# Cross-attention query projection moved from plain float32 products to split high/low float32r products, with its normalisation, buffers and synchronisation

A Trainium2 kernel in raw Bass, reviewed for correctness before it was run.

## The reference

~~~python
import jax, jax.numpy as jnp
from jax import lax
import numpy as np
D_MODEL = 1024
BATCH = 1
SEQ = 1024
DEPTH = 1
MEM_LEN = 256
D_MIX = D_MODEL
GLA_WIDTH = D_MIX // 2
GLA_HEADS = 4
GLA_DV = GLA_WIDTH // GLA_HEADS
GLA_DK = GLA_DV // 2
GLA_KEY_WIDTH = GLA_HEADS * GLA_DK
GATE_RANK = 16
GATE_TAU = 16.0
CHUNK = 64
CONV_WIDTH = D_MIX - GLA_WIDTH
CONV_KERNEL = 31
IN_SIZES = (GLA_KEY_WIDTH, GLA_KEY_WIDTH, GLA_WIDTH, GLA_WIDTH, GATE_RANK, GATE_RANK, 2 * CONV_WIDTH)
IN_WIDTH = sum(IN_SIZES)
XATTN_HEADS = 4
XATTN_DH = D_MODEL // XATTN_HEADS
N_EXPERTS = 32
TOP_K = 4
D_FF_EXPERT = D_MODEL
SWIGLU_ALPHA = 1.702
SWIGLU_LIMIT = 7.0
MOE_BLOCK = 128
RMS_EPS = 1e-6
LN_EPS = 1e-5
kernel_name = "hybrid_gla_conformer_moe_encoder"
def rms_norm(x, g):
    xf = x.astype(jnp.float32)
    y = xf * lax.rsqrt(jnp.mean(xf * xf, axis=-1, keepdims=True) + RMS_EPS)
    return (y * g.astype(jnp.float32)).astype(x.dtype)
def layer_norm(x, g, b):
    xf = x.astype(jnp.float32)
    mu = jnp.mean(xf, axis=-1, keepdims=True)
    var = jnp.mean(jnp.square(xf - mu), axis=-1, keepdims=True)
    y = (xf - mu) * lax.rsqrt(var + LN_EPS)
    return (y * g.astype(jnp.float32) + b.astype(jnp.float32)).astype(x.dtype)
def gla_direction(q, k, v, log_a, strict):
    B, H, S, dk = q.shape
    dv = v.shape[-1]
    n = S // CHUNK
    qc = q.astype(jnp.float32).reshape(B, H, n, CHUNK, dk)
    kc = k.astype(jnp.float32).reshape(B, H, n, CHUNK, dk)
    vc = v.astype(jnp.float32).reshape(B, H, n, CHUNK, dv)
    bcum = jnp.cumsum(log_a.astype(jnp.float32).reshape(B, H, n, CHUNK, dk), axis=-2)
    b_last = bcum[..., -1:, :]
    idx = jnp.arange(CHUNK)
    mask = (idx[:, None] > idx[None, :]) if strict else (idx[:, None] >= idx[None, :])
    diff = bcum[..., :, None, :] - bcum[..., None, :, :]
    decay = jnp.exp(jnp.where(mask[:, :, None], diff, -jnp.inf))
    scores = jnp.einsum('bhnid,bhnjd,bhnijd->bhnij', qc, kc, decay)
    o_intra = jnp.einsum('bhnij,bhnjv->bhniv', scores, vc)
    u = jnp.einsum('bhncd,bhncv->bhndv', kc * jnp.exp(b_last - bcum), vc)
    a_chunk = jnp.exp(b_last[..., 0, :])
    def step(state, inp):
        a, uc = inp
        return a[..., None] * state + uc, state
    init = jnp.zeros((B, H, dk, dv), jnp.float32)
    _, s_in = lax.scan(step, init, (jnp.moveaxis(a_chunk, 2, 0), jnp.moveaxis(u, 2, 0)))
    s_in = jnp.moveaxis(s_in, 0, 2)
    o_inter = jnp.einsum('bhncd,bhndv->bhncv', qc * jnp.exp(bcum), s_in)
    return (o_intra + o_inter).reshape(B, H, S, dv)
def gla_group(q, k, v, r, gf, gb, w2_f, b_f, w2_b, b_b, norm_g):
    B, S, _ = q.shape
    def heads(t, d):
        return t.reshape(B, S, GLA_HEADS, d).transpose(0, 2, 1, 3)
    qh = heads(q, GLA_DK) * (GLA_DK ** -0.5)
    kh = heads(k, GLA_DK)
    vh = heads(v, GLA_DV)
    la_f = heads(jax.nn.log_sigmoid((gf @ w2_f + b_f).astype(jnp.float32)) / GATE_TAU, GLA_DK)
    la_b = heads(jax.nn.log_sigmoid((gb @ w2_b + b_b).astype(jnp.float32)) / GATE_TAU, GLA_DK)
    flip = lambda t: t[:, :, ::-1]
    o_f = gla_direction(qh, kh, vh, la_f, strict=False)
    o_b = flip(gla_direction(flip(qh), flip(kh), flip(vh), flip(la_b), strict=True))
    o = rms_norm(o_f + o_b, norm_g)
    o = o.transpose(0, 2, 1, 3).reshape(B, S, GLA_WIDTH)
    return (o * jax.nn.silu(r.astype(jnp.float32))).astype(q.dtype)
def conv_group(glu_in, conv_w, conv_b, ln_g, ln_b):
    a, g = jnp.split(glu_in, 2, axis=-1)
    u = a * jax.nn.sigmoid(g)
    pad = (CONV_KERNEL - 1) // 2
    y = lax.conv_general_dilated(
        u, conv_w[:, None, :].astype(u.dtype), window_strides=(1,), padding=[(pad, pad)],
        dimension_numbers=('NWC', 'WIO', 'NWC'), feature_group_count=CONV_WIDTH) + conv_b
    return jax.nn.silu(layer_norm(y, ln_g, ln_b))
def memory_cross_attention(h, m, wq, wk, wv, wo):
    B, S, _ = h.shape
    M = m.shape[1]
    q = (h @ wq).reshape(B, S, XATTN_HEADS, XATTN_DH)
    k = (m @ wk).reshape(B, M, XATTN_HEADS, XATTN_DH)
    v = (m @ wv).reshape(B, M, XATTN_HEADS, XATTN_DH)
    s = jnp.einsum('bqhd,bkhd->bhqk', q, k).astype(jnp.float32) * (XATTN_DH ** -0.5)
    p = jax.nn.softmax(s, axis=-1).astype(v.dtype)
    o = jnp.einsum('bhqk,bkhd->bqhd', p, v).reshape(B, S, D_MODEL)
    return o @ wo
def moe_ffn(h, router_w, router_b, w_up, b_up, w_down, b_down):
    B, S, D = h.shape
    T = B * S
    ht = h.reshape(T, D)
    logits = (ht @ router_w + router_b).astype(jnp.float32)
    top_vals, top_idx = lax.top_k(logits, TOP_K)
    gates = jax.nn.softmax(top_vals, axis=-1)
    A = T * TOP_K
    flat_e = top_idx.reshape(A)
    flat_tok = jnp.arange(A, dtype=jnp.int32) // TOP_K
    order = jnp.argsort(flat_e, stable=True)
    sorted_e = flat_e[order]
    sorted_tok = flat_tok[order]
    counts = jnp.bincount(flat_e, length=N_EXPERTS)
    padded = ((counts + MOE_BLOCK - 1) // MOE_BLOCK) * MOE_BLOCK
    starts = jnp.cumsum(counts) - counts
    pends = jnp.cumsum(padded)
    pstarts = pends - padded
    rank = jnp.arange(A, dtype=jnp.int32) - starts[sorted_e]
    dest = pstarts[sorted_e] + rank
    n_blocks = (A + N_EXPERTS * (MOE_BLOCK - 1) + MOE_BLOCK - 1) // MOE_BLOCK
    n_rows = n_blocks * MOE_BLOCK
    xs = jnp.zeros((n_rows, D), ht.dtype).at[dest].set(ht[sorted_tok])
    block_start = jnp.arange(n_blocks, dtype=pends.dtype) * MOE_BLOCK
    block_e = jnp.clip(jnp.searchsorted(pends, block_start, side='right'), 0, N_EXPERTS - 1)
    def expert_block(args):
        xb, e = args
        gu = xb @ w_up[e] + b_up[e]
        x_glu = jnp.minimum(gu[:, :D_FF_EXPERT], SWIGLU_LIMIT)
        x_lin = jnp.clip(gu[:, D_FF_EXPERT:], -SWIGLU_LIMIT, SWIGLU_LIMIT)
        hid = x_glu * jax.nn.sigmoid(SWIGLU_ALPHA * x_glu) * (x_lin + 1)
        return hid @ w_down[e] + b_down[e]
    ys = lax.map(expert_block, (xs.reshape(n_blocks, MOE_BLOCK, D), block_e)).reshape(n_rows, D)
    w_sorted = gates.reshape(A)[order].astype(ys.dtype)
    out = jax.ops.segment_sum(ys[dest] * w_sorted[:, None], sorted_tok, num_segments=T)
    return out.reshape(B, S, D).astype(h.dtype)
def setup_inputs(seed: int = 0) -> dict:
    key = jax.random.key(seed)
    ks = jax.random.split(key, 32)
    f32 = jnp.float32
    nrm = lambda k, shape, s: jax.random.normal(k, shape, f32) * s
    L = DEPTH
    return {
        "x": nrm(ks[0], (BATCH, SEQ, D_MODEL), 1.0),
        "mem": nrm(ks[1], (BATCH, MEM_LEN, D_MODEL), 1.0),
        "norm_mix_g": 1.0 + nrm(ks[2], (L, D_MODEL), 0.02),
        "w_in": nrm(ks[3], (L, D_MODEL, IN_WIDTH), D_MODEL ** -0.5),
        "gate_w2_fwd": nrm(ks[4], (L, GATE_RANK, GLA_KEY_WIDTH), GATE_RANK ** -0.5),
        "gate_b_fwd": nrm(ks[5], (L, GLA_KEY_WIDTH), 0.1),
        "gate_w2_bwd": nrm(ks[6], (L, GATE_RANK, GLA_KEY_WIDTH), GATE_RANK ** -0.5),
        "gate_b_bwd": nrm(ks[7], (L, GLA_KEY_WIDTH), 0.1),
        "gla_norm_g": 1.0 + nrm(ks[8], (L, GLA_DV), 0.02),
        "conv_w": nrm(ks[9], (L, CONV_KERNEL, CONV_WIDTH), CONV_KERNEL ** -0.5),
        "conv_b": nrm(ks[10], (L, CONV_WIDTH), 0.02),
        "conv_ln_g": 1.0 + nrm(ks[11], (L, CONV_WIDTH), 0.02),
        "conv_ln_b": nrm(ks[12], (L, CONV_WIDTH), 0.02),
        "w_out": nrm(ks[13], (L, D_MIX, D_MODEL), D_MIX ** -0.5),
        "norm_xattn_g": 1.0 + nrm(ks[14], (L, D_MODEL), 0.02),
        "norm_mem_g": 1.0 + nrm(ks[15], (L, D_MODEL), 0.02),
        "xattn_wq": nrm(ks[16], (L, D_MODEL, D_MODEL), D_MODEL ** -0.5),
        "xattn_wk": nrm(ks[17], (L, D_MODEL, D_MODEL), D_MODEL ** -0.5),
        "xattn_wv": nrm(ks[18], (L, D_MODEL, D_MODEL), D_MODEL ** -0.5),
        "xattn_wo": nrm(ks[19], (L, D_MODEL, D_MODEL), D_MODEL ** -0.5),
        "norm_ffn_g": 1.0 + nrm(ks[20], (L, D_MODEL), 0.02),
        "router_w": nrm(ks[21], (L, D_MODEL, N_EXPERTS), D_MODEL ** -0.5),
        "router_b": nrm(ks[22], (L, N_EXPERTS), 0.01),
        "exp_w_up": nrm(ks[23], (L, N_EXPERTS, D_MODEL, 2 * D_FF_EXPERT), D_MODEL ** -0.5),
        "exp_b_up": nrm(ks[24], (L, N_EXPERTS, 2 * D_FF_EXPERT), 0.02),
        "exp_w_down": nrm(ks[25], (L, N_EXPERTS, D_FF_EXPERT, D_MODEL), D_FF_EXPERT ** -0.5),
        "exp_b_down": nrm(ks[26], (L, N_EXPERTS, D_MODEL), 0.02),
        "final_norm_g": 1.0 + nrm(ks[27], (D_MODEL,), 0.02),
    }
def reference(x, mem, norm_mix_g, w_in, gate_w2_fwd, gate_b_fwd, gate_w2_bwd, gate_b_bwd,
              gla_norm_g, conv_w, conv_b, conv_ln_g, conv_ln_b, w_out, norm_xattn_g,
              norm_mem_g, xattn_wq, xattn_wk, xattn_wv, xattn_wo, norm_ffn_g, router_w,
              router_b, exp_w_up, exp_b_up, exp_w_down, exp_b_down, final_norm_g):
    splits = []
    off = 0
    for size in IN_SIZES[:-1]:
        off += size
        splits.append(off)
    for l in range(DEPTH):
        h = rms_norm(x, norm_mix_g[l])
        q, k, v, r, gf, gb, glu = jnp.split(h @ w_in[l], splits, axis=-1)
        a_out = gla_group(q, k, v, r, gf, gb, gate_w2_fwd[l], gate_b_fwd[l],
                          gate_w2_bwd[l], gate_b_bwd[l], gla_norm_g[l])
        b_out = conv_group(glu, conv_w[l], conv_b[l], conv_ln_g[l], conv_ln_b[l])
        x = x + (jnp.concatenate([a_out, b_out], axis=-1) @ w_out[l]).astype(x.dtype)
        h = rms_norm(x, norm_xattn_g[l])
        m = rms_norm(mem, norm_mem_g[l])
        x = x + memory_cross_attention(h, m, xattn_wq[l], xattn_wk[l], xattn_wv[l],
                                       xattn_wo[l]).astype(x.dtype)
        h = rms_norm(x, norm_ffn_g[l])
        x = x + moe_ffn(h, router_w[l], router_b[l], exp_w_up[l], exp_b_up[l],
                        exp_w_down[l], exp_b_down[l]).astype(x.dtype)
    return rms_norm(x, final_norm_g)
_drawn_inputs = setup_inputs
def setup_inputs(seed=0):
    import zlib
    import numpy as np
    out = dict(_drawn_inputs(seed))
    spreads = {}
    factors = {'norm_xattn_g': 4.807,
     'norm_mem_g': 3.534,
     'exp_b_up': 5.799,
     'exp_b_down': 17.812,
     'final_norm_g': 9.719,
     'norm_ffn_g': 3.727,
     'router_b': 6.42}
    for name, (base, spread) in spreads.items():
        noise = np.random.default_rng([zlib.crc32(name.encode()), seed]).standard_normal(out[name].shape)
        drawn = base * np.exp(spread * noise) if base else spread * noise
        out[name] = __import__('jax').numpy.asarray(drawn.astype(out[name].dtype))
    for name, factor in factors.items():
        out[name] = (out[name] * factor).astype(out[name].dtype)
    return out
~~~

## The kernel before

This version passed the check below.

Parts that the change does not touch are left out, as marked.

~~~python
from contextlib import ExitStack
import concourse.bass as bass
from concourse import mybir
F = mybir.dt.float32
FR = mybir.dt.float32r
BF = mybir.dt.bfloat16
I32 = mybir.dt.int32
U32 = mybir.dt.uint32
U8 = mybir.dt.uint8
ALU = mybir.AluOpType
ACT = mybir.ActivationFunctionType
X = mybir.AxisListType.X
P = 128
S = 1024
D = 1024
KT = D // P
TT = S // P
MT = 2
GH, GDV, GDK = 4, 128, 64
GK = GH * GDK
GW = GH * GDV
CW_ = 512
CT = CW_ // P
TAPS = 31
PAD = TAPS // 2
RANK = 16
TAU = 16.0
XH = 4
XDH = D // XH
E = 32
TOPK = 4
FF = 1024
ALPHA, LIMIT = 1.702, 7.0
RMS_EPS, LN_EPS = 1e-6, 1e-5
# ... lines 35 to 38 left out
NBLK = (S * TOPK + E * (P - 1) + P - 1) // P
NB = 66
NVIS = (S * TOPK + E * (2 * P - 1)) // (2 * P)
NV = NVIS + 3
RT_M, RT_GD = 9, 17
LEVELS = [64, 32, 16, 8, 4, 2, 1]
KIB = 1024
BASE = 16512
def build(nc, A):
    with ExitStack() as ctx:
        def sb(name, shape, dt, kib):
            return nc.alloc_sbuf_tensor_at(name, shape, dt, offset=BASE + int(kib * KIB))
        def sem(name):
            return ctx.enter_context(nc.semaphore(name))
        arena = ctx.enter_context(nc.sbuf_tensor("arena", [P, 212800], U8))
        assert arena is not None
        PS = ctx.enter_context(nc.psum_tensor("PS", [P, 8, 512], F))
        NR = 4
# ... lines 57 to 59 left out
        EX = sb("EX", [P, 2, S], F, 48)
        KQ = sb("KQ", [P, 2, S], F, 56)
        KQ2 = sb("KQ2", [P, 2, S], F, 120)
        KEt = sb("KEt", [P, 4, 512], F, 48)
        SR = sb("SR", [P, TT, GW], F, 157)
        xres = sb("xres", [P, TT, D], F, 64)
        qT = sb("qT", [P, 2, S], F, 64)
        kT = sb("kT", [P, 2, S], F, 72)
        v_tm = sb("v_tm", [P, TT, GW], F, 80)
        r_tm = sb("r_tm", [P, TT, GW], F, 96)
        UW = S + 2 * PAD
        u_pad = sb("u_pad", [P, CT, UW], F, 112)
        qxT = sb("qxT", [P, KT, S], F, 149)
        mT = sb("mT", [P, KT, MT * P], F, 173)
        sig = sb("sig", [P, S], F, 129)
        yT = sb("yT", [P, CT, S], F, 133)
        mem_tm = sb("mem_tm", [P, MT, D], F, 133)
        Bf = sb("Bf", [P, S], F, 149)
        Rb = sb("Rb", [P, S], F, 153)
        Ssc = sb("Ssc", [P, 2, TT, P], F, 157)
        ST = sb("ST", [P, 2, TT, P], F, 165)
        aT = sb("aT", [P, CT, S], F, 149)
        kx = sb("kx", [P, KT, MT * P], F, 181)
        vx = sb("vx", [P, MT, D], F, 112)
        XN = sb("XN", [P, 2, D], F, 189)
        gT = sb("gT", [2 * RANK, S], F, 189)
        pr = sb("pr", [P, 2, MT * P], F, 130)
        pT = sb("pT", [P, 2, MT, S], F, 133)
        oxH = sb("oxH", [P, KT, S], FR, 32)
        oxL = sb("oxL", [P, KT, S], FR, 149)
        woH = [sb(f"woH{i}", [P, KT, 256], FR, 96 + 16 * i) for i in range(2)]
        woL = [sb(f"woL{i}", [P, KT, 256], FR, 104 + 16 * i) for i in range(2)]
        ident = sb("ident", [P, P], F, 197)
        ones = sb("ones", [P, P], F, 197.5)
        before = sb("before", [P, P], F, 198)
        masks = sb("masks", [P, 7, P], U8, 198.5)
        W2 = sb("W2", [2 * RANK, 2, GK], F, 199.5)
        PV = sb("PV", [P, 64], F, 201.5)
        CWT = sb("CWT", [P, TAPS * CT], F, 201.75)
        ngb = sb("ngb", [P, GDV], F, 202.25)
        st8 = sb("st8", [P, 4, 32], F, 202.75)
        TTd = sb("TTd", [P, 2, 2, TT], F, 203.25)
        smx = sb("smx", [P, 4, 4], F, 203.4375)
        xor = sb("xor", [P, P], I32, 203.5)
        mtmp = sb("mtmp", [P, P], F, 204)
        PVr = sb("PVr", [64, P], F, 204.5)
        CWr = sb("CWr", [TAPS * CT, P], F, 205)
        pid = sb("pid", [P, 8], F, 205.5)
        iot = sb("iot", [P, P], F, 206)
        h3T = sb("h3T", [P, 2, KT, P], F, 96)
        rw = sb("rw", [P, KT, E], F, 104)
        h3 = sb("h3", [P, TT, D], F, 32)
        rbb = sb("rbb", [P, E], F, 105)
        LG = sb("LG", [P, TT, E], F, 106)
        MX = sb("MX", [P, TT, 8], F, 107)
        IX = sb("IX", [P, TT, 8], U32, 107.25)
        IXf = sb("IXf", [P, TT, 8], F, 107.5)
        gsum = sb("gsum", [P, 2, TT], F, 107.75)
        OH = sb("OH", [P, TT, TOPK, E], F, 108)
        M = sb("M", [P, TT, E], F, 112)
# ... lines 120 to 126 left out
        GD = sb("GD", [P, TT, E], F, 132)
        GDT = sb("GDT", [E, S], F, 133)
# ... lines 129 to 138 left out
        TM = sb("TM", [P, NB], U32, 199)
        EB = sb("EB", [P, NV], F, 199.375)
        VT = sb("VT", [P, 3, NV], I32, 199.625)
# ... lines 142 to 145 left out
        SEL = sb("SEL", [P, P], BF, 200.75)
        vt = sb("vt", [P, 4, NV], F, 201)
        NRAW, NSPL = 4, 4
# ... lines 149 to 165 left out
        h3_dram = nc.dram_tensor("h3_scratch", (S, D), F, kind="Internal").ap()
        ys_dram = nc.dram_tensor("ys_scratch", ((NBLK + 1) * P, D), F, kind="Internal").ap()
# ... lines 168 to 171 left out
        s_pvt = sem("vectors_transposed")
        s_pvc = sem("vectors_ready")
        s_ring = [sem(f"chunk_loaded{i}") for i in range(NR)]
        s_xld = [sem(f"x_loaded{i}") for i in range(4)]
        norms = {}
        for n in ("m", "x", "y", "z"):
            norms[n] = {k: sem(f"norm_{n}_{k}") for k in
                        ("stats_by_scalar", "stats_by_vector", "scaled", "turned") + ("drained",) * (n != "z")}
        norms["m"]["loaded"] = sem("memory_loaded")
        s_mm = {k: sem(f"{k}_product") for k in ("mem", "in", "out", "q", "o")}
        s_dr = {k: sem(f"{k}_drained") for k in ("mem", "in", "out", "q", "o")}
        s_pad = sem("margins_zeroed")
        s_u = sem("glu_ready")
        s_cv = sem("conv_tap")
        s_lnp, s_lna, s_lnv = sem("ln_by_tensor"), sem("ln_by_scalar"), sem("ln_by_vector")
        s_z, s_zabs, s_zln, s_zmin, s_la, s_scan, s_tot, s_rb, s_dec = (
            sem(n) for n in ("gate_product", "gate_abs", "gate_softplus", "gate_min", "log_decay", "scanned",
                             "totals", "suffix_ready", "window_decay"))
        s_sub, s_ex, s_kq, s_gram, s_sel = (
            sem(n) for n in ("exponent_ready", "decay_ready", "decayed_kq", "gram_product", "scores_selected"))
        s_ket, s_kev, s_U, s_st, s_st0, s_op, s_oe = (
            sem(n) for n in ("k_turned", "k_token_major", "window_update", "state_ready", "state_zero", "gla_product",
                             "gla_drained"))
        s_axl, s_woh, s_wol, s_bld = (sem(n) for n in ("xout_lo", "wo_hi", "wo_lo", "expert_biases_loaded"))
        s_sr, s_osq = sem("r_sigmoid"), sem("o_squares")
        s_ov, s_oa, s_at, s_ae = (sem(n) for n in ("o_norm_by_vector", "o_norm_by_scalar", "a_turned", "a_ready"))
        s_sc, s_sv, s_pe, s_pt, s_pc, s_av, s_ax = (
            sem(n) for n in ("xscores", "softmax_by_vector", "xprob", "xprob_turned", "xprob_T", "xvalue", "xout"))
        s_xre = sem("x_reloaded_and_rows_filled")
        s_out = [sem(f"out_stored{i}") for i in range(2)]
        s_rpar, s_ffg, s_h3s = sem("router_loaded"), sem("final_gain_loaded"), sem("h3_stored")
        s_h3e, s_lgp, s_lg, s_top, s_rt = (sem(n) for n in ("h3_turned_out", "logit_product", "logits", "top8", "routing_step"))
        s_gx, s_rk, s_rg, s_oh, s_tm, s_gdt, s_gde, s_bd, s_bdr = (
            sem(n) for n in ("gate_exp", "rank_product", "r_gated", "row_onehot", "token_map_product",
                             "gates_turned", "gates_turned_out", "bias_down_product", "bias_down_added"))
        s_bup, s_tab, s_rmi = sem("bias_parts"), sem("tables_ready"), sem("partition_ids")
        s_raw = [sem(f"expert_chunk_loaded{i}") for i in range(NRAW)]
        s_whi, s_wlv, s_wlp, s_wmm = (sem(n) for n in ("chunk_hi", "chunk_lo_by_vector", "chunk_lo_by_pool",
                                                       "chunk_multiplied"))
        s_idx, s_xsl, s_xt, s_xhi, s_xlo = (sem(n) for n in ("index_column", "tokens_gathered", "tokens_turned",
                                                             "tokens_hi", "tokens_lo"))
        s_bsel, s_g, s_upr, s_sg, s_hid, s_ht, s_hhi, s_hlo = (
            sem(n) for n in ("bias_selector", "glu_clamped", "up_banks_read", "expert_sigmoid", "hidden", "hidden_turned", "hidden_hi", "hidden_lo"))
        s_yev, s_yst = sem("rows_drained"), sem("rows_stored")
        s_yg = [sem(f"rows_gathered{i}") for i in range(8)]
        s_ac, s_fa, s_fv, s_fo = (sem(n) for n in ("row_added", "final_by_scalar", "final_by_vector",
                                                   "final_scaled"))
        w_in, w_out = A["w_in"][0], A["w_out"][0]
        wq, wk, wv, wo = (A[f"xattn_w{c}"][0] for c in "qkvo")
# ... lines 221 to 232 left out
        GX, GM, GA, ZB, CB, LG_, LB = 0, 8, 16, 24, 28, 32, 36
        NPV = 40
        def bank_groups(n, width=512):
            return PS[:, n % 8, 0:width]
        w_up, w_dn = A["exp_w_up"][0], A["exp_w_down"][0]
        UPCOL = [0, FF, 512, FF + 512]
# ... lines 239 to 251 left out
        def _(sp):
            sp.dma_start(mem_tm[:], mem_in).then_inc(norms["m"]["loaded"], 16)
            for i in range(4):
                sp.dma_start(xres[:, 2 * i:2 * i + 2, :], x_in[:, 2 * i:2 * i + 2, :]).then_inc(s_xld[i], 16)
            for g, (w, c0) in enumerate(chunks):
                if g >= NR:
                    sp.wait_ge(s_mm[used[g - NR][0]], used[g - NR][1])
                sp.dma_start(ring[:, g % NR], w[:, c0:c0 + 256].rearrange("(k p) n -> p k n", p=P)
                             ).then_inc(s_ring[g % NR], 16)
                if g == 18 + NR:
                    sp.wait_ge(s_const, 1)
# ... lines 263 to 265 left out
                    sp.wait_ge(s_oe, 2 * 16)
                    sp.dma_start(xres[:], x_in).then_inc(s_xre, 16)
            for t in range(TT):
                sp.wait_ge(norms["z"]["scaled"], t + 1)
                sp.dma_start(h3_dram[P * t:P * (t + 1), :], h3[:, t, :]).then_inc(s_h3s, 16)
            def load_chunk(t, c, e_up, e_dn, fresh=False):
                if not fresh:
                    wait_lo(sp, t, c - NRAW)
# ... lines 274 to 300 left out
            wait_lo(sp, used_ + 1, 0)
            sp.dma_start(fgb[:], A["final_norm_g"].partition_broadcast(P)).then_inc(s_ffg, 16)
            for t in range(TT):
                sp.wait_ge(s_fo, t + 1)
# ... lines 305 to 308 left out
        def _(pool):
# ... lines 310 to 325 left out
            for c in range(CT):
                pool.wait_ge(s_dr["in"], 2 + 8 * (c // 2) + 4 + 2 * (c % 2 + 1))
                uc = u_pad[:, c, PAD:PAD + S]
                nc.gpsimd.tensor_tensor(uc, uc, sig[:], ALU.mult).then_inc(s_u, 1)
            pool.wait_ge(s_sr, 2 * TT)
            pool.wait_ge(s_dr["in"], 58)
            pool.wait_ge(s_par, 12 * 16)
            nc.gpsimd.tensor_tensor(r_tm[:], r_tm[:], SR[:], ALU.mult).then_inc(s_rg, 1)
            pool.wait_ge(s_rg, 1)
            rg = r_tm[:].rearrange("p w (h c) -> p (w h) c", h=GH)
            nc.gpsimd.tensor_tensor(rg, rg, ngb[:].unsqueeze(1).broadcast_to([P, TT * GH, GDV]), ALU.mult
                                    ).then_inc(s_rg, 1)
            pool.wait_ge(s_mm["o"], 32)
            nc.gpsimd.memset(onesb[:], 1.0).then_inc(s_rmi, 1)
            nc.gpsimd.tensor_copy(beforeb[:], before[:]).then_inc(s_rmi, 1)
# ... lines 341 to 406 left out
        def _(act):
# ... lines 408 to 414 left out
            act.dma_start(CWr[:], A["conv_w"][0].rearrange("j (c p) -> (j c) p", p=P)).then_inc(s_par, 16)
            act.dma_start(ngb[:], A["gla_norm_g"][0].partition_broadcast(P)).then_inc(s_par, 16)
            def norm_stats(n, src, tiles):
                N = norms[n]
                for t in range(tiles):
# ... lines 420 to 423 left out
                    elif n == "y":
                        act.wait_ge(s_dr["out"], 24 + t + 1)
                    else:
                        act.wait_ge(s_dr["o"], 24 + t + 1)
                    if t:
                        act.wait_ge(N["stats_by_scalar"], t)
                    nc.scalar.activation(sig[:], src[:, t, :], ACT.Square,
                                         accum_out=st8[:, 0, t:t + 1]).then_inc(N["stats_by_scalar"], 1)
                act.wait_ge(N["stats_by_vector"], 1)
                nc.scalar.activation(st8[:, 2, 0:tiles], st8[:, 1, 0:tiles], ACT.Sqrt).then_inc(N["stats_by_scalar"], 1)
            norm_stats("m", mem_tm, MT)
            act.wait_ge(norms["m"]["stats_by_vector"], 2)
            act.wait_ge(norms["m"]["scaled"], MT)
            norm_stats("x", xres, TT)
            def drain(seg, n):
                act.wait_ge(s_mm[seg], n + 1)
                return s_dr[seg]
            def drain_memory(groups):
                for n in groups:
                    d = drain("mem", n)
                    dst = kx[:, n, :] if n < 8 else vx[:, n % 2, 256 * ((n - 8) // 2):256 * ((n - 8) // 2 + 1)]
                    nc.scalar.copy(dst, PS[:, 4 + n % 4, 0:256]).then_inc(d, 1)
            n = 0
            for th in range(2):
                d = drain("in", n)
                if n == 0:
                    act.wait_ge(norms["x"]["turned"], 2 * TT)
                nc.scalar.copy(gT[:, 512 * th:512 * (th + 1)], PS[0:2 * RANK, n % 8, :]).then_inc(d, 1)
                n += 1
            for c2 in range(2):
                for ft in range(2):
                    for th in range(2):
                        d = drain("in", n)
                        nc.scalar.copy(u_pad[:, 2 * c2 + ft, PAD + 512 * th:PAD + 512 * (th + 1)],
                                       bank_groups(n)).then_inc(d, 1)
                        n += 1
                for ft in range(2):
# ... lines 461 to 468 left out
            for dst, sc in ((qT, GDK ** -0.5), (kT, 1.0)):
                for ft in range(2):
                    for th in range(2):
                        d = drain("in", n)
                        if n == 18:
                            act.wait_ge(norms["x"]["scaled"], TT)
                        nc.scalar.mul(dst[:, ft, 512 * th:512 * (th + 1)], bank_groups(n), sc).then_inc(d, 1)
                        n += 1
            for dst in (v_tm, r_tm):
                for c2 in range(2):
                    for t in range(TT):
                        d = drain("in", n)
                        cols = slice(256 * c2, 256 * (c2 + 1))
                        if dst is r_tm:
                            nc.scalar.activation(SR[:, t, cols], bank_groups(n, 256), ACT.Sigmoid).then_inc(s_sr, 1)
                        nc.scalar.copy(dst[:, t, cols], bank_groups(n, 256)).then_inc(d, 1)
                        n += 1
            for c in range(CT):
                act.wait_ge(s_lnv, 2 * (c + 1))
                if c == 0:
                    act.wait_ge(s_mm["in"], 58)
                nc.scalar.activation(o_gla[:, 2 * c:2 * c + 2, :], yT[:, c, :].rearrange("p (a b) -> p a b", a=2),
                                     ACT.Square).then_inc(s_lna, 1)
# ... lines 492 to 503 left out
            for p in range(2):
# ... lines 505 to 516 left out
                for l in range(8):
                    act.wait_ge(s_sub, 8 * p + l + 1)
                    nc.scalar.activation(EX[:], EX[:], ACT.Exp, scale=1.0 / TAU).then_inc(s_ex, 1)
                    if l == 0:
                        drain_memory(range(8 * p + 4, 8 * p + 8))
                    if l == 7:
                        for b in range(4):
                            act.wait_ge(s_ket, 4 * p + b + 1)
                            nc.scalar.copy(KEt[:, b, :], PS[:, b, :]).then_inc(s_kev, 1)
                act.wait_ge(s_U, 14 * (p + 1))
                nc.scalar.activation(EX[:, 0, :], Bf[:], ACT.Exp, scale=1.0 / TAU)
                nc.scalar.activation(EX[:, 1, :], Rb[:], ACT.Exp, scale=1.0 / TAU).then_inc(s_ex, 1)
                for n in range(16):
                    act.wait_ge(s_op, 16 * p + n + 1)
                    w, hh = n // 2, n % 2
                    h = 2 * p + hh
                    nc.scalar.activation(sig[:, P * (n % 8):P * (n % 8 + 1)], PS[:, n % 4, 0:P], ACT.Square,
                                         accum_out=st8[:, 0, GH * w + h:GH * w + h + 1]).then_inc(s_osq, 1)
                    nc.scalar.copy(o_gla[:, w, GDV * h:GDV * (h + 1)], PS[:, n % 4, 0:P]).then_inc(s_oe, 1)
            act.wait_ge(s_ov, 1)
            nc.scalar.activation(st8[:, 2, :], st8[:, 1, :], ACT.Sqrt).then_inc(s_oa, 1)
            for b in range(2):
                for c in range(CT):
                    n = 2 * c + b
                    act.wait_ge(s_at, CT * b + c + 1)
                    nc.scalar.copy(aT[:, c, 512 * b:512 * (b + 1)], PS[:, n, :]).then_inc(s_ae, 1)
            norm_stats("y", xres, TT)
            for n in range(16):
                d = drain("q", n)
                nc.scalar.copy(qxT[:, n // 2, 512 * (n % 2):512 * (n % 2 + 1)], bank_groups(n)).then_inc(d, 1)
            def xprob_drain(h, t):
                i = TT * h + t
                act.wait_ge(s_pt, i + 1)
                nc.scalar.copy(pT[:, h % 2, :, P * t:P * (t + 1)],
                               PS[:, 2 + i % 2, 0:256].rearrange("p (m c) -> p m c", m=MT)).then_inc(s_pc, 1)
            g_o = len(chunks) - 4
            def split_wo(c):
                act.wait_ge(s_ring[(g_o + c) % NR], 16 * ((g_o + c) // NR + 1))
                if c >= 2:
                    act.wait_ge(s_mm["o"], TT * (c - 1))
                nc.scalar.copy(woH[c % 2][:], ring[:, (g_o + c) % NR]).then_inc(s_woh, 1)
            split_wo(0)
            for h in range(XH):
                for t in range(TT):
                    n = TT * h + t
                    act.wait_ge(s_sv, 4 * n + 2)
                    if n >= 2:
                        act.wait_ge(s_pt, n - 1)
                    nc.scalar.activation(pr[:, n % 2, :], PS[:, n % 2, 0:256], ACT.Exp, bias=smx[:, n % 4, 1:2],
                                         scale=XDH ** -0.5, accum_out=smx[:, n % 4, 2:3]).then_inc(s_pe, 1)
                    if t >= 1:
                        xprob_drain(h, t - 1)
                xprob_drain(h, TT - 1)
                for b in range(4):
                    m = 4 * h + b
# ... lines 572 to 574 left out
            for c in range(1, 4):
                split_wo(c)
            act.wait_ge(s_mm["o"], 24)
            act.dma_start(gfb[:], A["norm_ffn_g"][0].partition_broadcast(P)).then_inc(s_rpar, 16)
            act.dma_start(rw[:], A["router_w"][0].rearrange("(k p) e -> p k e", p=P)).then_inc(s_rpar, 16)
            act.dma_start(rbb[:], A["router_b"][0].partition_broadcast(P)).then_inc(s_rpar, 16)
            norm_stats("z", xres, TT)
            act.wait_ge(s_mm["o"], 32)
            act.dma_start(bdn[:], A["exp_b_down"][0]).then_inc(s_bld, 16)
            for i in range(3):
                act.dma_start(bstage[E * i:E * (i + 1), :], A["exp_b_up"][0]).then_inc(s_bld, 16)
            for t in range(TT):
                for b in range(2):
                    act.wait_ge(norms["z"]["turned"], 2 * t + b + 1)
                    if t >= 2:
                        act.wait_ge(s_lgp, t - 1)
# ... lines 591 to 594 left out
            for b in range(2):
                act.wait_ge(s_gdt, b + 1)
                nc.scalar.copy(GDT[:, 512 * b:512 * (b + 1)], PS[0:E, b, :]).then_inc(s_gde, 1)
            def split_hi(t, c, first=False):
                wait_raw(act, t, c)
                if not first:
                    wait_multiplied(act, t, c - NSPL)
                nc.scalar.copy(whi[:, chunk_slot(c, NSPL), :], raw[:, chunk_slot(c, NRAW), :]).then_inc(s_whi, 1)
            def two_blocks(t):
                return act.value_load(VT[0:1, 2, bass.ds(t, 1)], min_val=0, max_val=1)
            def turned_hi(turned, t, hi, blocks, done):
                act.wait_ge(turned, t + 1)
                for b in range(blocks):
                    for i in range(2):
# ... lines 609 to 647 left out
            used_ = act.value_load(usedb[0:1, 0:1], min_val=1, max_val=NVIS)
            nc.scalar.copy(smx[:, 0, 0:1], st8[:, 0, 0:1]).then_inc(s_yev, 1)
            nc.scalar.copy(smx[:, 0, 1:2], st8[:, 0, 0:1]).then_inc(s_yev, 1)
            tokens_hi(0)
            both0 = two_blocks(0)
# ... lines 653 to 693 left out
        def _(dve):
# ... lines 695 to 706 left out
            def norm_scale(n, src, tiles, g, dst):
                N = norms[n]
# ... lines 709 to 763 left out
            dve.wait_ge(s_lna, 5)
            nc.vector.reciprocal(sig[:], sig[:]).then_inc(s_lnv, 1)
            dve.wait_ge(s_lnv, 11)
            for c in range(CT):
# ... lines 768 to 774 left out
            for p in range(2):
# ... lines 776 to 785 left out
                dve.wait_ge(s_zln, 2 * (p + 1))
                nc.vector.tensor_tensor(EX[:], EX[:], KQ[:], ALU.subtract).then_inc(s_la, 1)
                dve.wait_ge(s_la, p + 1)
                for d, dst in ((0, Bf), (1, Rb)):
# ... lines 790 to 800 left out
                dve.wait_ge(s_tot, 2 * (p + 1))
                nc.vector.tensor_tensor(Rb[:], EX[:, 1, :], Rb[:], ALU.subtract).then_inc(s_rb, 1)
                dve.wait_ge(s_rb, 2 * p + 1)
                tot = lambda d: TTd[:, 0, d, :].unsqueeze(2).broadcast_to([P, TT, P])
                nc.vector.tensor_tensor(wins(Rb[:]), wins(Rb[:]), tot(1), ALU.add).then_inc(s_rb, 1)
                dve.wait_ge(s_rb, 2 * p + 2)
                def exponents(l):
# ... lines 808 to 811 left out
                    B_, R_, K_, Q_ = v3(Bf[:]), v3(Rb[:]), v3(EX[:, 0, :]), v3(EX[:, 1, :])
                    nc.vector.tensor_tensor(K_[:, :, 0, :], bref, B_[:, :, 0, :], ALU.subtract)
                    nc.vector.tensor_tensor(K_[:, :, 1, :], rref, R_[:, :, 1, :], ALU.subtract)
                    nc.vector.tensor_tensor(Q_[:, :, 0, :], R_[:, :, 0, :], rref, ALU.subtract)
                    nc.vector.tensor_tensor(Q_[:, :, 1, :], B_[:, :, 1, :], bref, ALU.subtract).then_inc(s_sub, 1)
                def select(l):
                    for b in range(4):
                        hh, half = b // 2, b % 2
                        L = 8 * p + l
# ... lines 821 to 833 left out
                for l in range(7):
# ... lines 835 to 843 left out
                    else:
                        nc.vector.tensor_tensor(wins(EX[:, 0, :]), tot(0), wins(Bf[:]), ALU.subtract)
                        nc.vector.tensor_tensor(wins(EX[:, 1, :]), tot(1), wins(Rb[:]),
                                                ALU.subtract).then_inc(s_sub, 1)
                    select(l)
                dve.wait_ge(s_ex, 9 * p + 8)
# ... lines 850 to 875 left out
            nc.vector.tensor_scalar(st8[:, 1, :], st8[:, 0, :], 1.0 / GDV, RMS_EPS, ALU.mult, ALU.add
                                    ).then_inc(s_ov, 1)
            dve.wait_ge(s_oa, 1)
            nc.vector.reciprocal(st8[:, 3, :], st8[:, 2, :]).then_inc(s_ov, 1)
            dve.wait_ge(s_ov, 2)
            dve.wait_ge(s_rg, 2)
            rg = r_tm[:].rearrange("p w (h c) -> p (w h) c", h=GH)
            half = TT * GH // 2
            for b in range(2):
                hs = slice(half * b, half * (b + 1))
                nc.vector.tensor_tensor(og[:, hs], og[:, hs], st8[:, 3, hs].unsqueeze(2).broadcast_to([P, half, P]),
                                        ALU.mult).then_inc(s_ov, 1)
                dve.wait_ge(s_ov, 3 + 2 * b)
                nc.vector.tensor_tensor(og[:, hs], og[:, hs], rg[:, hs], ALU.mult).then_inc(s_ov, 1)
            def add_residual(seg, then=lambda c: None):
                for c in range(4):
                    for t in range(TT):
                        n = TT * c + t
                        dve.wait_ge(s_mm[seg], n + 1)
                        xs = xres[:, t, 256 * c:256 * (c + 1)]
                        nc.vector.tensor_tensor(xs, xs, bank_groups(n, 256), ALU.add).then_inc(s_dr[seg], 1)
                    then(c)
            dve.wait_ge(s_xre, 32)
            add_residual("out")
            norm_scale("y", xres, TT, GA, hT)
            def wo_lo(c):
                dve.wait_ge(s_woh, c + 1)
                nc.vector.tensor_tensor(woL[c % 2][:], ring[:, (len(chunks) - 4 + c) % NR], woH[c % 2][:].bitcast(F),
                                        ALU.subtract).then_inc(s_wol, 1)
            def xout_lo(h):
                for b in range(4):
                    dve.wait_ge(s_ax, 4 * h + b + 1)
                    k, cols = 2 * h + b // 2, slice(512 * (b % 2), 512 * (b % 2 + 1))
                    nc.vector.tensor_tensor(oxL[:, k, cols], PS[:, 4 + b, :], oxH[:, k, cols].bitcast(F),
                                            ALU.subtract).then_inc(s_axl, 1)
            wo_lo(0)
            for h in range(XH):
                for t in range(TT):
                    n = TT * h + t
                    dve.wait_ge(s_sc, n + 1)
                    if n >= 4:
                        dve.wait_ge(s_sv, 4 * (n - 3))
                    m = smx[:, n % 4, :]
                    nc.vector.reduce_max(m[:, 0:1], PS[:, n % 2, 0:256], X).then_inc(s_sv, 1)
                    dve.wait_ge(s_sv, 4 * n + 1)
                    nc.vector.tensor_scalar(m[:, 1:2], m[:, 0:1], -(XDH ** -0.5), None, ALU.mult).then_inc(s_sv, 1)
                    dve.wait_ge(s_pe, n + 1)
                    nc.vector.reciprocal(m[:, 3:4], m[:, 2:3]).then_inc(s_sv, 1)
                    dve.wait_ge(s_sv, 4 * n + 3)
                    nc.vector.tensor_scalar(pr[:, n % 2, :], pr[:, n % 2, :], m[:, 3:4], None,
# ... lines 926 to 931 left out
            N = norms["z"]
            dve.wait_ge(N["stats_by_scalar"], TT)
            nc.vector.tensor_scalar(st8[:, 1, 0:TT], st8[:, 0, 0:TT], 1.0 / D, RMS_EPS, ALU.mult, ALU.add
                                    ).then_inc(N["stats_by_vector"], 1)
            dve.wait_ge(N["stats_by_scalar"], TT + 1)
            nc.vector.reciprocal(st8[:, 3, 0:TT], st8[:, 2, 0:TT]).then_inc(N["stats_by_vector"], 1)
            dve.wait_ge(N["stats_by_vector"], 2)
            dve.wait_ge(s_rpar, 3 * 16)
            def logits(t):
# ... lines 941 to 946 left out
            for t in range(TT):
                if t == 0:
                    dve.wait_ge(s_mm["o"], 32)
                nc.vector.scalar_tensor_tensor(out=h3[:, t, :], in0=xres[:, t, :], scalar=st8[:, 3, t:t + 1],
                                               in1=gfb[:], op0=ALU.mult, op1=ALU.mult).then_inc(N["scaled"], 1)
                if t >= 2:
                    logits(t - 2)
# ... lines 954 to 1183 left out
        def _(pe):
# ... lines 1185 to 1189 left out
            def norm_turn(n, tiles):
                N = norms[n]
# ... lines 1192 to 1205 left out
            def group(seg, n, out, lhs, rhs):
                if n >= 8:
                    pe.wait_ge(s_dr[seg], n - 7)
                for k in range(KT):
                    ins = pe.matmul(out, lhs(k), rhs(k), start=(k == 0), stop=(k == KT - 1))
                ins.then_inc(s_mm[seg], 1)
            def chunk_T(seg, src, fts=2, width=512):
                nonlocal g, n
                arrived()
# ... lines 1215 to 1232 left out
            def memory_chunk(c):
                nonlocal g
                arrived()
                for i in range(2):
                    m = 2 * c + i
                    if m >= 4:
                        pe.wait_ge(s_dr["mem"], m - 3)
                    for k in range(KT):
                        w = ring[:, g % NR, k, :]
# ... lines 1242 to 1245 left out
                        ins = pe.matmul(PS[:, 4 + m % 4, 0:256], lhs, rhs, start=(k == 0), stop=(k == KT - 1))
                    ins.then_inc(s_mm["mem"], 1)
                g += 1
            n = 0
# ... lines 1250 to 1252 left out
            for c in range(4):
                chunk_tm("in", lambda k: hT[:, k, :], TT)
            pe.wait_ge(s_dr["in"], 58)
            pe.wait_ge(s_cv, TAPS * CT)
            for th in range(2):
# ... lines 1258 to 1268 left out
            for p in range(2):
# ... lines 1270 to 1279 left out
                for l in range(8):
                    L = 8 * p + l
# ... lines 1282 to 1288 left out
                    K_, Q_ = (kT[:, p, :], qT[:, p, :]) if l == 0 else (
# ... lines 1290 to 1298 left out
                    if l == 0:
                        memory_chunk(4 * p + 2)
                        memory_chunk(4 * p + 3)
                        pe.wait_ge(s_dr["mem"], 8 * (p + 1))
                pe.wait_ge(s_kq, 9 * p + 8)
                pe.wait_ge(s_sel, 32 * (p + 1))
# ... lines 1305 to 1321 left out
                for i in range(16):
                    w, hh = i // 2, i % 2
                    h = 2 * p + hh
                    if i >= 4:
                        pe.wait_ge(s_oe, 16 * p + i - 3)
                    o = PS[:, i % 4, 0:P]
                    hp = slice(GDK * hh, GDK * (hh + 1))
                    tw = slice(P * w, P * (w + 1))
                    pe.matmul(o, Ssc[:, hh, w, :], v_tm[:, w, P * h:P * (h + 1)], start=True, stop=False)
                    pe.matmul(o, KQ[hp, 0, tw], ST[hp, 0, w, :], start=False, stop=False)
                    pe.matmul(o, KQ[hp, 1, tw], ST[hp, 1, w, :], start=False, stop=True).then_inc(s_op, 1)
            pe.wait_ge(s_oe, 32)
            for b in range(2):
                pe.wait_ge(s_ov, 4 + 2 * b)
                for c in range(CT):
                    for i in range(4):
                        ins = pe.transpose(PS[:, 2 * c + b, P * i:P * (i + 1)],
                                           o_gla[:, 4 * b + i, P * c:P * (c + 1)], ident[:])
                    ins.then_inc(s_at, 1)
            pe.wait_ge(s_ae, 8)
            pe.wait_ge(s_lnv, 19)
            n = 0
            for c in range(4):
                chunk_tm("out", lambda k: aT[:, k, :] if k < CT else yT[:, k - CT, :], TT)
            pe.wait_ge(s_dr["out"], 32)
            norm_turn("y", TT)
            n = 0
            for c in range(4):
                chunk_T("q", hT)
            pe.wait_ge(s_dr["q"], 16)
            for h in range(XH):
                def turn(t):
                    i = TT * h + t
                    pe.wait_ge(s_sv, 4 * (i + 1))
                    if i >= 2:
                        pe.wait_ge(s_pc, i - 1)
                    for m in range(MT):
                        ins = pe.transpose(PS[:, 2 + i % 2, P * m:P * (m + 1)], pr[:, i % 2, P * m:P * (m + 1)],
                                           ident[:])
                    ins.then_inc(s_pt, 1)
                for t in range(TT):
                    i = TT * h + t
                    if i >= 2:
                        pe.wait_ge(s_pe, i - 1)
                    for k in range(2):
                        ins = pe.matmul(PS[:, i % 2, 0:256], qxT[:, 2 * h + k, P * t:P * (t + 1)],
                                        kx[:, 2 * h + k, :], start=(k == 0), stop=(k == 1))
                    ins.then_inc(s_sc, 1)
                    if t:
                        turn(t - 1)
                turn(TT - 1)
                pe.wait_ge(s_pc, TT * (h + 1))
                if h:
# ... lines 1375 to 1382 left out
            for c in range(4):
                pe.wait_ge(s_wol, c + 1)
                for t in range(TT):
                    n = TT * c + t
                    if n >= 8:
                        pe.wait_ge(s_dr["o"], n - 7)
                    tile = slice(P * t, P * (t + 1))
                    for k in range(KT):
                        for i, (a, b) in enumerate(((oxH, woH), (oxH, woL), (oxL, woH))):
                            ins = pe.matmul(bank_groups(n, 256), a[:, k, tile], b[c % 2][:, k, :],
                                            start=(k == 0 and i == 0), stop=(k == KT - 1 and i == 2))
                    ins.then_inc(s_mm["o"], 1)
            pe.wait_ge(s_dr["o"], 32)
            def router(t):
                pe.wait_ge(s_h3e, 2 * (t + 1))
# ... lines 1398 to 1405 left out
            for t in range(TT):
                pe.wait_ge(norms["z"]["scaled"], t + 1)
                if t >= 2:
                    pe.wait_ge(s_h3e, 2 * (t - 1))
                for b in range(2):
                    for k in range(4):
                        ins = pe.transpose(PS[:, 2 * (t % 2) + b, P * k:P * (k + 1)],
                                           h3[:, t, P * (4 * b + k):P * (4 * b + k + 1)], ident[:])
                    ins.then_inc(norms["z"]["turned"], 1)
                if t:
                    router(t - 1)
# ... lines 1417 to 1469 left out
            def turn_hidden(t, both):
# ... lines 1471 to 1474 left out
                with pe.Else():
                    turn(hid, 1, s_ht)
            def products(i, blocks, hi, lo, k0, slot, start, stop):
                for kk in range(4):
                    k = k0 + kk
# ... lines 1480 to 1538 left out
_INS = ["x", "mem", "norm_mix_g", "w_in", "gate_w2_fwd", "gate_b_fwd", "gate_w2_bwd", "gate_b_bwd",
# ... lines 1540 to 1542 left out
def kernel(**inputs):
# ... lines 1544 to 1548 left out
    for name in _INS:
        a = np.ascontiguousarray(inputs[name])
        arrays["in_" + name] = a
        aps[name] = nc.dram_tensor("in_" + name, a.shape, mybir.dt.from_np(a.dtype), kind="ExternalInput").ap()
    aps["out"] = nc.dram_tensor("out_y", (1, S, D), F, kind="ExternalOutput").ap()
# ... lines 1554 to 1557 left out
~~~

## The change

The query projection `h @ wq` is to run on the tensor engine as three float32r products (high by high, high by low, low by high) instead of full float32 ones, as the output projection `wo` already does. The norm gain is loaded across the partitions and applied token-major, so that each transposed bank can be split directly into `hH` (ScalarE) and `hL` (VectorE). The query weights are split the same way: the high part goes to one of two `wqH` buffers, and the low part is written in place over the ring slot as `wqL`. All new buffers reuse SBUF that is dead at that point.

~~~diff
--- before.py
+++ after.py
@@ -84,8 +84,13 @@
         XN = sb("XN", [P, 2, D], F, 189)
         gT = sb("gT", [2 * RANK, S], F, 189)
         pr = sb("pr", [P, 2, MT * P], F, 130)
         pT = sb("pT", [P, 2, MT, S], F, 133)
+        gxb = sb("gxb", [P, D], F, 173)
+        hH = sb("hH", [P, KT, S], FR, 32)
+        hL = [sb(f"hL{i}", [P, 4, S], FR, 96 + 37 * i) for i in range(2)]
+        wqH = [sb(f"wqH{i}", [P, KT, 256], FR, 120 + 69 * i) for i in range(2)]
+        wqL = sb("wqL", [P, NR, KT, 256], FR, 0)
         oxH = sb("oxH", [P, KT, S], FR, 32)
         oxL = sb("oxL", [P, KT, S], FR, 149)
         woH = [sb(f"woH{i}", [P, KT, 256], FR, 96 + 16 * i) for i in range(2)]
         woL = [sb(f"woL{i}", [P, KT, 256], FR, 104 + 16 * i) for i in range(2)]
@@ -192,8 +197,9 @@
         s_ket, s_kev, s_U, s_st, s_st0, s_op, s_oe = (
             sem(n) for n in ("k_turned", "k_token_major", "window_update", "state_ready", "state_zero", "gla_product",
                              "gla_drained"))
         s_axl, s_woh, s_wol, s_bld = (sem(n) for n in ("xout_lo", "wo_hi", "wo_lo", "expert_biases_loaded"))
+        s_gxb, s_hh, s_wqh, s_wql = (sem(n) for n in ("xattn_gain_loaded", "hidden_states_hi", "wq_hi", "wq_lo"))
         s_sr, s_osq = sem("r_sigmoid"), sem("o_squares")
         s_ov, s_oa, s_at, s_ae = (sem(n) for n in ("o_norm_by_vector", "o_norm_by_scalar", "a_turned", "a_ready"))
         s_sc, s_sv, s_pe, s_pt, s_pc, s_av, s_ax = (
             sem(n) for n in ("xscores", "softmax_by_vector", "xprob", "xprob_turned", "xprob_T", "xvalue", "xout"))
@@ -539,12 +545,31 @@
                 for c in range(CT):
                     n = 2 * c + b
                     act.wait_ge(s_at, CT * b + c + 1)
                     nc.scalar.copy(aT[:, c, 512 * b:512 * (b + 1)], PS[:, n, :]).then_inc(s_ae, 1)
+            act.wait_ge(s_mm["mem"], 16)
+            act.dma_start(gxb[:], A["norm_xattn_g"][0].partition_broadcast(P)).then_inc(s_gxb, 16)
+            g_q = len(chunks) - 8
+            def split_wq(c):
+                act.wait_ge(s_ring[(g_q + c) % NR], 16 * ((g_q + c) // NR + 1))
+                if c == 1:
+                    act.wait_ge(norms["y"]["turned"], 2 * TT)
+                if c >= 2:
+                    act.wait_ge(s_mm["q"], 4 * (c - 1))
+                nc.scalar.copy(wqH[c % 2][:], ring[:, (g_q + c) % NR]).then_inc(s_wqh, 1)
+            split_wq(0)
             norm_stats("y", xres, TT)
+            for n in range(2 * TT):
+                t, b = n // 2, n % 2
+                act.wait_ge(norms["y"]["turned"], n + 1)
+                nc.scalar.copy(hH[:, 4 * b:4 * b + 4, P * t:P * (t + 1)],
+                               PS[:, 2 * (t % 4) + b, :].rearrange("p (k c) -> p k c", k=4)).then_inc(s_hh, 1)
+            split_wq(1)
             for n in range(16):
                 d = drain("q", n)
                 nc.scalar.copy(qxT[:, n // 2, 512 * (n % 2):512 * (n % 2 + 1)], bank_groups(n)).then_inc(d, 1)
+                if n in (3, 7):
+                    split_wq(n // 4 + 2)
             def xprob_drain(h, t):
                 i = TT * h + t
                 act.wait_ge(s_pt, i + 1)
                 nc.scalar.copy(pT[:, h % 2, :, P * t:P * (t + 1)],
@@ -896,9 +921,40 @@
                         nc.vector.tensor_tensor(xs, xs, bank_groups(n, 256), ALU.add).then_inc(s_dr[seg], 1)
                     then(c)
             dve.wait_ge(s_xre, 32)
             add_residual("out")
-            norm_scale("y", xres, TT, GA, hT)
+            def wq_lo(c):
+                slot = (len(chunks) - 8 + c) % NR
+                dve.wait_ge(s_wqh, c + 1)
+                nc.vector.tensor_tensor(wqL[:, slot], ring[:, slot], wqH[c % 2][:].bitcast(F), ALU.subtract
+                                        ).then_inc(s_wql, 1)
+            def hidden_states_lo(t):
+                for b in range(2):
+                    dve.wait_ge(s_hh, 2 * t + b + 1)
+                    cols = slice(P * t, P * (t + 1))
+                    nc.vector.tensor_tensor(hL[b][:, :, cols],
+                                            PS[:, 2 * (t % 4) + b, :].rearrange("p (k c) -> p k c", k=4),
+                                            hH[:, 4 * b:4 * b + 4, cols].bitcast(F), ALU.subtract
+                                            ).then_inc(norms["y"]["drained"], 1)
+            N = norms["y"]
+            wq_lo(0)
+            dve.wait_ge(N["stats_by_scalar"], TT)
+            nc.vector.tensor_scalar(st8[:, 1, 0:TT], st8[:, 0, 0:TT], 1.0 / D, RMS_EPS, ALU.mult, ALU.add
+                                    ).then_inc(N["stats_by_vector"], 1)
+            dve.wait_ge(N["stats_by_scalar"], TT + 1)
+            nc.vector.reciprocal(st8[:, 3, 0:TT], st8[:, 2, 0:TT]).then_inc(N["stats_by_vector"], 1)
+            dve.wait_ge(N["stats_by_vector"], 2)
+            dve.wait_ge(s_gxb, 16)
+            for t in range(TT):
+                if t >= 2:
+                    dve.wait_ge(N["turned"], 2 * (t - 1))
+                nc.vector.scalar_tensor_tensor(out=XN[:, t % 2, :], in0=xres[:, t, :], scalar=st8[:, 3, t:t + 1],
+                                               in1=gxb[:], op0=ALU.mult, op1=ALU.mult).then_inc(N["scaled"], 1)
+                if t:
+                    hidden_states_lo(t - 1)
+            hidden_states_lo(TT - 1)
+            for c in range(1, 4):
+                wq_lo(c)
             def wo_lo(c):
                 dve.wait_ge(s_woh, c + 1)
                 nc.vector.tensor_tensor(woL[c % 2][:], ring[:, (len(chunks) - 4 + c) % NR], woH[c % 2][:].bitcast(F),
                                         ALU.subtract).then_inc(s_wol, 1)
@@ -1344,11 +1400,25 @@
             for c in range(4):
                 chunk_tm("out", lambda k: aT[:, k, :] if k < CT else yT[:, k - CT, :], TT)
             pe.wait_ge(s_dr["out"], 32)
             norm_turn("y", TT)
-            n = 0
             for c in range(4):
-                chunk_T("q", hT)
+                pe.wait_ge(s_wql, c + 1)
+                slot = g % NR
+                for i in range(4):
+                    n = 4 * c + i
+                    ft, th = i // 2, i % 2
+                    if n >= 8:
+                        pe.wait_ge(s_dr["q"], n - 7)
+                    w, rows = slice(P * ft, P * (ft + 1)), slice(512 * th, 512 * (th + 1))
+                    for k in range(KT):
+                        wh, wl = wqH[c % 2][:, k, w], wqL[:, slot, k, w]
+                        xh, xl = hH[:, k, rows], hL[k // 4][:, k % 4, rows]
+                        pe.matmul(bank_groups(n), wh, xh, start=(k == 0), stop=False)
+                        pe.matmul(bank_groups(n), wh, xl, start=False, stop=False)
+                        ins = pe.matmul(bank_groups(n), wl, xh, start=False, stop=(k == KT - 1))
+                    ins.then_inc(s_mm["q"], 1)
+                g += 1
             pe.wait_ge(s_dr["q"], 16)
             for h in range(XH):
                 def turn(t):
                     i = TT * h + t
~~~

## The check

The check is the build for the chip, then a run in the instruction-level simulator with its race detector on. The run must end, and the outputs must be finite and agree with the reference within bounds. The ways it can end:

A. it passes
B. a data race: two accesses to the same memory (SBUF, PSUM or DRAM) that nothing orders, a PSUM bank conflict among them
C. a semaphore race: a wait that different increments can meet, or an increment or clear that is not ordered with a wait and can change what the wait sees
D. deadlock or hang: instructions wait on each other for ever, whether the build finds the cycle, the simulator stops, or the run times out
E. NaN or inf turns up in an output or on the way
F. wrong values: finite, but they differ from the reference by more than the check allows
G. a read of memory that was never written or still holds another tile's data, or an access out of bounds
H. the build refuses the kernel: no space, an operand or instruction that the hardware rules do not allow, or a check of the builder such as low-precision accumulation
I. the chip stops the program with an error

## The review, before the run

**Overlays (KiB offsets).** This is the main risk, since every new tensor aliases an old one.
- `gxb` 173–177 lies in `mT`. Its DMA follows `act.wait_ge(s_mm["mem"], 16)`, when the last read of `mT` is done. `qxT` (149–181) overwrites it only after `s_mm["q"]`. That is behind PE's waits on all eight `scaled` increments, so VectorE's reads of `gxb` are finished.
- `hH` 32–64 covers `o_gla`, `EX`, `KQ` and evidently `hT`. ScalarE's first write waits for `turned` 1, which PE issues after `s_dr["out"]` 32 and all GLA work.
- `hL[0]` 96–112 covers `r_tm`. VectorE is its last reader (`og * rg`), and Pool's writes were awaited through `s_rg` 2. `woH0`/`woL0` return there only after ScalarE has drained q group 15.
- `hL[1]` 133–149 covers `yT`. PE's last reads of `yT` are the `out` products, which precede every `turned`. `pT` comes after the q drains.
- `wqH[0]` 120–128 covers `KQ2`, which is dead once ScalarE has seen `s_at` 8. `vx` ends at 120 and is not touched.
- `wqH[1]` 189–197 is exactly `XN`. `split_wq(1)` waits for `turned` 2*TT = 16, so every transpose has read it. `kx` ends at 189 and `ident` starts at 197.

**Ring slots.** The order is DMA, ScalarE (`s_ring`), VectorE in place (`s_wqh`), PE (`s_wql`), then SP's reload on `s_mm["q"]`, which still receives four increments per chunk. The in-place subtraction has identical input and output addresses. Eleven `in`, eight `mem`, four `out`, four `q` and four `o` chunks give 31, so the first q chunk is 23, in slot 3. PE's `g` and VectorE's `len(chunks) - 8 + c` agree.

**`wqH` reuse.** c = 2 waits for `s_mm["q"]` 4 and c = 3 for 8, which is when PE has finished chunks 0 and 1. VectorE's read in `wq_lo` precedes those products through `s_wql`.

**Counts and deadlock.**
- `s_hh` gets 16 and its last wait is 2*7+1+1 = 16. `s_wqh` and `s_wql` get four each.
- `split_wq(0)` needs q chunk 0, hence `out` product 8. That depends on VectorE's `add_residual`, which comes before `wq_lo(0)`, and on no later ScalarE work.
- PE chunk 2 needs `s_wql` 3, hence `split_wq(2)` after drain 3, hence PE chunk 0. No cycle results. Chunk 3 is the same with drain 7 and chunk 1.
- In the norm, VectorE writes tile t before draining t-1 and waits for `turned` 2*(t-1) before reusing an `XN` half. ScalarE copies each bank as it is turned. PE's bank reuse from tile 4 needs tile 0 drained, which VectorE did at t = 1.
- `stats_by_scalar` 8 then 9, and `stats_by_vector` 1 then 2, match `norm_stats`.

**PSUM.** ScalarE and VectorE read the same bank, in order through `s_hh`. PE rewrites it only after `drained`. The Trainium skill's PSUM page counts two engines reading one bank at the same time as a collision, so this order is necessary, and it is present. In the products, group n ≥ 8 waits for `s_dr["q"]` n-7.

**Least trusted place.** The body of `norm_turn` is not shown. It must use banks `2 * (t % 4) + b`, count two `drained` per tile, and end by waiting for all 16. Otherwise chunk 0 could read `hH`/`hL` or rewrite banks early, since `s_wql` 1 is raised before the norm. The removed code called `chunk_T("q", hT)` directly after `norm_turn`, and `group` waits only from n = 8. The final wait must therefore already be there, and bank-by-bank counting fits `turned`.

**Shapes and dtypes.** `hL[k // 4][:, k % 4, rows]` matches how the four blocks per bank are stored. Both matmul operands are FR, written by ScalarE copies or VectorE subtractions, as in the `wo` path. Each output is 512 fp32, one bank. Every element read has been written. VectorE has one PSUM input. About 150 semaphores are in use, below the 256 on the core, of which some are reserved.

**Numerics.** Only low by low is dropped, as in the `wo` path that already passes. Scores have a spread of roughly 17, so errors near fp32 rounding remain small after softmax. The gain moves before the transpose, which is equivalent.

Chances: A 86%, B 4%, C 1%, D 3%, E 1%, F 2%, G 1%, H 2%, I 0%.
Forecast: A

## The result

The version passed the check.

## Which parts matter

Each of these was run through the same check:

- the change without its part at lines 900 to 900 (from `norm_scale("y", xres, TT, GA, hT)`) of the kernel before: failed with a data race ("PsumBankConflict: PSUM bank conflict (core 0): Activation READ(PS) and the earlier DVE READ(PS) both use PSUM bank 0, partitions 0-31, and nothing orders them: the earlier instruction is DVE instruction #507 and engine Activation is only synchronized with DVE instructions through #505. Two engines may not access one 2048-byte PSUM bank within the same 32-partition quadrant at the same time, reads included and whether or not their bytes overlap (here partitions 0-127 on DVE and 0-127 on Activation): the bank is one single-ported RAM per partition and the ")
- the change without its part at lines 1348 to 1350 (from `n = 0`) of the kernel before: read memory that it had not written, or went out of bounds ("RuntimeError: Attempt to read data for sbuf tensor ring_49 (id: 7) accessed memory that's potentially conflicting with /   - wqL_85 (line 50, ")

## Why

The run passed. The two runs with a part left out show two places where the parts of the change depend on each other.

**Two readers of one PSUM bank.** The normalised tiles are turned by PE into banks that ScalarE copies into `hH` and VectorE then subtracts into `hL`. What keeps the two reads apart is `dve.wait_ge(s_hh, 2 * t + b + 1)`, which is met by ScalarE's copy of that same bank. The count runs to 2*7+1+1 = 16, and ScalarE gives 16.

With the old `norm_scale("y", xres, TT, GA, hT)` kept in place of the new VectorE block, the run failed. The message was "PSUM bank conflict (core 0): Activation READ(PS) and the earlier DVE READ(PS) both use PSUM bank 0". Two reads are enough; no write is needed. The same hybrid would also never raise `s_wql`, so PE would wait at `pe.wait_ge(s_wql, c + 1)`, but the conflict was reported first.

A wait one step too low, `2 * t + b`, would leave VectorE free to read a bank together with ScalarE (not run).

**The ring slot under two names.** `wqL` lies on the ring at offset 0, and VectorE writes it over the slot it reads. The chain has five steps:
- The DMA fills the slot.
- ScalarE copies it after `s_ring`.
- VectorE rewrites it after `dve.wait_ge(s_wqh, c + 1)`.
- PE reads `wqL[:, slot, k, w]` after `s_wql`.
- SP reloads the slot after `s_mm["q"]`.

Between the rewrite and the reload nothing reads `ring` at that slot. With PE's old `chunk_T("q", hT)` left in, the run stopped: "Attempt to read data for sbuf tensor ring_49 (id: 7) accessed memory that's potentially conflicting with" `wqL_85`. The message does not name the reader; `chunk_T` is the reader that was put back.

**Weight halves.** `wqH[1]` covers 189 to 197 KiB, which is `XN`. `split_wq(1)` waits for 16 `turned`, so every transpose has read `XN`. ScalarE's copy loop has already waited for 16 on its last trip, so this wait only restates the order. `wqH[0]` is rewritten for c = 2 after drain 3, and `drain` has by then waited for `s_mm["q"]` 4. For c = 3, which rewrites `wqH[1]`, it is drain 7 and `s_mm["q"]` 8. A call of `split_wq(1)` moved above the copy loop without its wait would let ScalarE overwrite `XN` under PE (not run).

**Other overlays.** `gxb` (173 to 177) starts where `SR` ends and lies in `mT`, whose last products are awaited by `act.wait_ge(s_mm["mem"], 16)`. `hL[0]` lies on `r_tm`, and `hL[1]` lies on `yT`. `yT`'s last reads are the `out` products, which PE issues before any `turned`.

**No cycle.** PE's chunk 2 needs `s_wql` 3, which needs `split_wq(2)`, which follows drain 3 and so needs no query product later than chunk 0. Chunk 3 in the same way needs none later than chunk 1.

**Numbers.** Of the four partial products only low by low is dropped, and the output agreed within the check's bounds.

**What stays open.** The end of `norm_turn` is left out. Query groups 0 to 7 have no `s_dr["q"]` wait. Chunk 1 waits for `s_wql` 2, which VectorE raises after its last drain, but `s_wql` 1 is raised before VectorE's part of the norm. The order between the last drains and the products of chunk 0 must therefore lie in the left-out lines, and the passing run shows that it exists. No run isolates the waits on `s_gxb`, `s_wqh` or `turned`. The numerical margin is not shown.

## On a chip

The pass leaves open whether float32r products on a chip round as the simulator's do, so the margin of the three-product split is unproven there; nothing shown settles this. The bank order rests on semaphores in the code, and the Trainium skill's PSUM page says that two engines reading one bank and quadrant together raise an error and mostly return wrong data, so that order matters on the chip as well.

## The review in hindsight

The review was right, and the deciding steps were "ScalarE and VectorE read the same bank, in order through `s_hh`" and the five-step order under "Ring slots". The two runs with a part left out fail at those two places: the first with a conflict of two reads, the second with a read of `ring` under `wqL`. It also named the body of `norm_turn` as the weak point and argued from the removed code that the closing wait was already there, which the pass bears out.

One step is looser than it reads. It says that `out` product 8 "depends on VectorE's `add_residual`". The shown `group` waits only from `if n >= 8:`, so the first eight products need no drain at all, provided `chunk_tm` goes through it. The true dependence is weaker, so the verdict stands.

The argument also leaves out that SP waits for `s_oe` 32 in the loop that loads the chunks. ScalarE raises those counts earlier in its program than `split_wq(0)`, so no cycle comes of it.

## What to carry to other kernels

When a change adds a second engine that reads a PSUM bank, order it against the reader already there, not only against the writer: two reads of one bank in the same quadrant by two engines that nothing orders are a conflict, as the first run with a part left out shows. When a buffer is rewritten in place under a second name, move every reader that comes after the rewrite to the new name, and check that nothing reads the old name between the rewrite and the next write of it. When lines are left out, state which wait the order must rest on and test it against the code that was replaced.
